# A change to a kernel

A Trainium2 kernel in raw Bass. Each change is traced through the code before it is run; then its result is given, and at the end why.

## The inputs

From the reference program:

~~~python
D_MODEL = 2048
BATCH = 1
SEQ = 256
DEPTH = 1
RET_HEADS = 4
RET_QK_DIM = 64
RET_V_DIM = 128
RET_WIDTH = RET_HEADS * RET_V_DIM
RET_CHUNK = 128
RET_COLS = 2 * RET_HEADS * RET_QK_DIM + 2 * RET_WIDTH
RWKV_HEADS = 8
RWKV_HEAD_DIM = 64
RWKV_WIDTH = RWKV_HEADS * RWKV_HEAD_DIM
RWKV_DECAY_RANK = 96
RWKV_A_RANK = 96
RWKV_GATE_RANK = 256
RWKV_GN_EPS = 64e-5
RWKV_COLS = 3 * RWKV_WIDTH + RWKV_DECAY_RANK + RWKV_A_RANK + RWKV_GATE_RANK
MOBA_HEADS = 8
MOBA_HEAD_DIM = 128
MOBA_WIDTH = MOBA_HEADS * MOBA_HEAD_DIM
MOBA_BLOCK = 256
MOBA_TOPK = 3
MOBA_Q_CHUNK = 32
MOBA_COLS = 3 * MOBA_WIDTH
NEG_INF = -1e30
MIX_WIDTH = RET_WIDTH + RWKV_WIDTH + MOBA_WIDTH
IN_COLS = RET_COLS + RWKV_COLS + MOBA_COLS
D_FF = 5632
CONV_WIDTH = 3
NORM_EPS = 1e-6
D_MIX = D_MODEL
D_FOURIER = D_MIX // 2
N_FOURIER_GROUPS = 4
FOURIER_GROUP = D_FOURIER // N_FOURIER_GROUPS
D_MLSTM = D_MIX - D_FOURIER
N_MLSTM_HEADS = 4
HEAD_V = D_MLSTM // N_MLSTM_HEADS
HEAD_QK = HEAD_V // 2
def setup_inputs(seed=0):
    out = dict(first_inputs(seed))
    for name, value in second_inputs(seed + 1).items():
        if name != "x":
            out[name + "_2"] = value
    return out
def setup_inputs(seed=0):
    import zlib
    import numpy as np
    out = dict(_drawn_inputs(seed))
    spreads = {}
    factors = {'rwkv_w_up': 8.0,
     'rwkv_a0': 8.0,
     'rwkv_k_k': 8.0,
     'rwkv_k_a': 8.0,
     'rwkv_ln_w': 8.0,
     'rwkv_ln_b': 8.0,
     'ffn_conv_b': 8.0,
     'norm_mix': 3.687,
     'norm_ffn': 3.528,
     'norm1_w_2': 8.0,
     'mlstm_norm_w_2': 28.191,
     'norm2_w_2': 8.0,
     'b_conv_2': 8.0,
     'norm_f_w_2': 7.708}
    for name, (base, spread) in spreads.items():
        noise = np.random.default_rng([zlib.crc32(name.encode()), seed]).standard_normal(out[name].shape)
        drawn = base * np.exp(spread * noise) if base else spread * noise
        out[name] = __import__('jax').numpy.asarray(drawn.astype(out[name].dtype))
    for name, factor in factors.items():
        out[name] = (out[name] * factor).astype(out[name].dtype)
    return out
~~~

## The kernel

This version passes the check below. Parts that the changes do not touch are left out, as marked.

~~~python
from contextlib import ExitStack, contextmanager
import numpy as np
import concourse.bass as bass
from concourse import mybir
F32 = mybir.dt.float32
F32R = mybir.dt.float32r
ALU = mybir.AluOpType
ACT = mybir.ActivationFunctionType
AX_X = mybir.AxisListType.X
P = 128
S = 256
D = 2048
# ... lines 13 to 34 left out
for _name, _n in [("c", 32), ("bada", 192), ("norm_mix", 16), ("norm_ffn", 16), ("norm_final", 16),
                  ("norm1", 16), ("norm2", 16), ("norm_f", 16), ("mu", 16), ("w0", 4), ("a0", 4),
                  ("k_k", 4), ("k_a", 4), ("r_k", 4), ("ln_w", 4), ("ln_b", 4), ("mlstm_norm", 8),
                  ("bgates", 16)]:
    COLS[_name] = _at
    _at += _n
# ... lines 41 to 48 stand in the diff
NTABS = _at
N_KEPT = TABS["id64"][0] + TABS["id64"][1]
START_UNITS = 16
START_PAIRS = 4
SPOTS1 = (32, 36, 40, 44, 48, 52, 56, 60, 64, 68, 72, 76, 80, 84, 88, 92, 104)
# ... lines 54 to 64 left out
    at = {}
# ... lines 66 to 77 left out
    at = {}
# ... lines 79 to 91 left out
def tables():
    t = np.zeros((P, NTABS), np.float32)
    def put(name, a):
        at, n = TABS[name]
        t[:, at:at + n] = np.asarray(a, np.float64).reshape(P, n)
    i = np.arange(P)
    row, col = i[:, None], i[None, :]
    same64 = row // 64 == col // 64
# ... lines 100 to 108 stand in the diff
    j = np.arange(S)[None, :]
    dist = (P + row) - j
    put("alibi", np.where(dist >= 0, -dist.astype(np.float64), -1e30))
    put("mfwd", np.where(dist >= 0, 0.0, -1e30))
    put("mbwd", np.where(j >= row, 0.0, -1e30))
    log_g = np.log1p(-np.exp2(-5.0 - np.arange(4)))
    q = np.arange(S)[None, :] - row
    put("retdecay", np.stack([np.where(q >= 0, np.exp(log_g[h] * np.maximum(q, 0)), 0.0) / 8.0
                              for h in range(4)], 1))
    put("tri", row <= col)
# ... lines 119 to 121 left out
    put("dft", cs.reshape(2, P, 512).transpose(1, 0, 2))
# ... lines 123 to 125 left out
        self.n, self.i, self.per, self.last = {}, None, {}, None
    def up(self, sem):
        self.n[sem] = self.n.get(sem, 0) + 1
        v = self.n[sem]
        self.last = (sem, v if self.i is None else v + self.per.get(sem, 0) * self.i)
        return sem, 1
    @contextmanager
    def loop(self, eng, count, per):
        before = dict(self.n)
# ... lines 135 to 137 left out
        for sem in set(self.n) | set(per):
# ... lines 139 to 141 left out
        self.i, self.per, self.last = None, {}, None
class Semaphores:
    def __init__(self, nc, ctx):
        def new(name):
            return ctx.enter_context(nc.semaphore(name))
# ... lines 147 to 149 left out
        self.step = new("step")
# ... lines 151 to 162 left out
        self.chain = new("chain")
# ... lines 164 to 169 left out
        self.d_done = new("d_done")
# ... lines 171 to 179 left out
        self.f_out = new("f_out")
        self.fh = new("fh")
# ... lines 182 to 196 left out
        self.h_out = new("h_out")
# ... lines 198 to 213 left out
        self.l2v = new("l2v")
# ... lines 215 to 221 left out
        self.masked = new("masked")
# ... lines 223 to 234 left out
        self.mt = new("mt")
        self.mt_turned = new("mt_turned")
        self.mu1_ready = new("mu1_ready")
        self.norm_dve = new("norm_dve")
        self.norm_pe = new("norm_pe")
# ... lines 240 to 246 stand in the diff
        self.ret_out = new("ret_out")
        self.ret_scores = new("ret_scores")
        self.ret_sd = new("ret_sd")
        self.ret_sq = new("ret_sq")
        self.ret_sum = new("ret_sum")
# ... lines 252 to 259 left out
        self.sc1 = new("sc1")
        self.sc1_out = new("sc1_out")
        self.sc2 = new("sc2")
        self.sc2_out = new("sc2_out")
# ... lines 264 to 267 left out
        self.t_ready = new("t_ready")
# ... lines 269 to 273 left out
        self.tx = new("tx")
        self.u_done = new("u_done")
        self.u_out = new("u_out")
# ... lines 277 to 280 left out
        self.wz = new("wz")
# ... lines 282 to 286 left out
        self.y_out = new("y_out")
# ... lines 288 to 290 left out
def build(nc, wstream, adastream, x_in, cols_in, conv_in, tabs_in, rw_in, wg_in, out):
    ctx = ExitStack()
    with ctx:
        sem = Semaphores(nc, ctx)
# ... lines 295 to 321 left out
        tabs, _ = sb("tabs", [P, N_KEPT])
# ... lines 323 to 334 left out
        psum = ctx.enter_context(nc.psum_tensor("psum", [P, 8, 512], F32))
        bank = [psum[:, b, :] for b in range(8)]
        def tab(name):
            a, n = TABS[name]
            return tabs[:, a:a + n]
        def col(name, i, n=1):
            return cols[:, COLS[name] + i:COLS[name] + i + n]
        ident, ones, blk64 = tab("ident"), tab("ones"), tab("blk64")
        def page(i):
            if i < 15:
                return arena[:, i, :]
            if i < 19:
                return xT[:, 4 * (i - 15):4 * (i - 14), :].rearrange("p a s -> p (a s)")
            return gsf[:, i - 19, :]
        def tiles(i):
            return page(i).rearrange("p (a s) -> p a s", s=S)
        def halves(i):
            return page(i).rearrange("p (a s) -> p a s", s=512)
# ... lines 353 to 358 left out
        def start_u(i):
            return tiles(13 + i % 2)[:, 0:2, :]
        def norm_u(i):
            return tiles(13 + i // 2 % 2)[:, 2 * (i % 2):2 * (i % 2) + 2, :]
        ms_part = page(12)[:, 0:2 * S]
        rstd_w, rstd1_w = bank[6][:, 0:S], bank[6][:, S:2 * S]
        def pair(p):
            return psum[:, 2 * p:2 * p + 2, :].rearrange("p b (h s) -> p (b h) s", s=S)
        def flat(p):
            return psum[:, 2 * p:2 * p + 2, :].rearrange("p b s -> p (b s)")
# ... lines 369 to 380 stand in the diff
        scores = arena[:, 11:13, :].rearrange("p a n -> p (a n)")[:, 0:1536].rearrange("p (h n) -> p h n", n=384)
        mscores = xT[:, 4:12, :].rearrange("p a n -> p (a n)")[:, 0:1536].rearrange("p (h n) -> p h n", n=384)
        decayT = page(19).rearrange("p (h n) -> p h n", n=S)
        alibi = page(20)[:, 0:S]
        MOBA = [(7, 8, 9, 14), (10, 1, 5, 2)]
        MIXED1 = [13, 15, 14, 2]
        def rows(h):
            return slice(64 * h, 64 * h + 64)
        def pe_mix1(pe, st, mm, part, spot):
            def group(g, k0=0, k1=GS, kks=(0, 1)):
                assert st["slabs"] == g * GS + k0, (st["slabs"], g, k0)
                st["slabs"] = g * GS + k1 if kks[-1] == 1 else g * GS + k0
                part(g * GS, pair_of(g), k0, k1, "tok" if g in (G_TV, G_MV0, G_MV1) else None, None, kks)
# ... lines 394 to 396 left out
            def fill(n):
                for _ in range(n):
                    g, k = divmod(halves_done[0], 2 * GS)
                    group(G_TV + g, k // 2, k // 2 + 1, (k % 2,))
                    halves_done[0] += 1
            for e, g in enumerate(LEAVING[:3]):
# ... lines 403 to 433 left out
            for b in range(2):
                ins = mm(bank[4 + b], blk64, halves(11)[:, b, :], True, True)
# ... lines 436 to 440 left out
            for b in range(2):
                ins = mm(bank[4 + b], blk64, halves(13)[:, b, :], True, True)
# ... lines 443 to 447 left out
            for src, ready_ in ((2, sem.bonus_ready), (4, sem.kt_ready), (5, sem.bt_ready), (1, sem.kh_ready)):
                pe.wait_ge(ready_, 1)
                for b in range(2):
# ... lines 451 to 453 left out
                    for j in range(4):
                        ins = nc.tensor.transpose(o[:, j * P:(j + 1) * P], tiles(src)[:, j, b * P:(b + 1) * P], ident)
                        if j == 3:
                            ins.then_inc(sem.turned, 1)
# ... lines 458 to 546 stand in the diff
                if c == 1:
# ... lines 548 to 564 stand in the diff
                ins = mm(bank[4 + b], blk64, halves(15)[:, b, :], True, True)
                if b:
                    ins.then_inc(sem.gn_mean, 1)
            spot()
            fill(2)
            pe.wait_ge(sem.yc_sq, 1)
            for b in range(2):
                ins = mm(bank[4 + b], blk64, halves(4)[:, b, :], True, True)
# ... lines 573 to 575 left out
            for h in range(4):
                o, r, tq = bank[(6, 4, 5, 6)[h]], rows(h % 2), h // 2
                if h == 1:
                    fill(1)
                    pe.wait_ge(sem.gn_ms, 1)
                if h == 3:
                    fill(2)
                    pe.wait_ge(sem.ret_masked, 1)
                mm(o[:, 0:S], tiles(18)[r, 2 + tq, 0:P], tiles(18)[r, tq, :], True)
                mm(o[:, S:S + P], tiles(18)[r, 2 + tq, P:S], tiles(18)[r, tq, P:S], True, True).then_inc(sem.ret_scores, 1)
            fill(1)
            pe.wait_ge(sem.ret_masked, 4)
            for h in range(4):
                o = bank[4 + h // 2][:, (h % 2) * S:(h % 2 + 1) * S]
                mm(o, halves(21)[:, 0, h * P:(h + 1) * P], scores[:, h, 0:S], h % 2 == 0, False)
# ... lines 591 to 601 left out
            def moba_scores(n):
                q, k, _, _ = MOBA[n]
                for h in range(4):
# ... lines 605 to 613 left out
                    mm(o[:, P:P + S], tiles(q)[:, h, P:S], tiles(k)[:, h, :], True, True).then_inc(sem.mo_scores, 1)
# ... lines 615 to 652 left out
        def act_mix1(act, copy, fn, his):
# ... lines 654 to 666 left out
            fn(tiles(3)[:, 0, :], tiles(3)[:, 0, :], ACT.Tanh).then_inc(sem.lora_act, 1)
            fn(halves(3)[:, 1, :], halves(3)[:, 1, :], ACT.Sigmoid).then_inc(sem.lora_act, 1)
# ... lines 669 to 687 left out
            copy(page(6), flat(2)).then_inc(sem.lora_out, 1)
# ... lines 689 to 695 left out
            for n in range(8):
# ... lines 697 to 701 left out
                copy(halves(7 + n // 2)[:, n % 2, :], bank[(6, 4, 5)[n % 3]]).then_inc(sem.turned_out, 1)
# ... lines 703 to 705 left out
                ahead[0] = G_TV * GS + f + 3
            for t in range(4):
                f = 8 * t
                upto(f + 2)
                if t in (1, 2):
# ... lines 711 to 728 stand in the diff
            act.wait_ge(sem.yc, 1)
            fn(page(4), page(15), ACT.Square).then_inc(sem.yc_sq, 1)
            upto(32 + 6)
            act.wait_ge(sem.gn_ms, 1)
            fn(page(4), page(4), ACT.Sqrt).then_inc(sem.gn_sd, 1)
            upto(32 + 8)
            act.wait_ge(sem.ret_values, 1)
            copy(page(13), flat(2))
# ... lines 737 to 751 left out
            def moba_turned(n, h):
                act.wait_ge(sem.mo_turned, 4 * n + h + 1)
                copy(scores[:, h, :], bank[(6, 4, 5, 6)[h]][:, 0:384]).then_inc(sem.mo_pt, 1)
            def moba_out(n):
                act.wait_ge(sem.mo_values, n + 1)
                copy(page(MOBA[n][3]), flat(2)).then_inc(sem.mo_out, 1)
            def mixed_hi(k):
                act.wait_ge(*((sem.ret_out, 1), (sem.rw_out, 1), (sem.mo_out, 1), (sem.mo_out, 2))[k])
                copy(mhi[:, 4 * k:4 * k + 4, :], tiles(MIXED1[k])).then_inc(sem.mix_hi, 1)
# ... lines 761 to 782 left out
        def dve_mix1(dve, at, st, tt, ts, stt, unit_rows):
            V = nc.vector
            ts(mu1[:, 0:16], col("mu", 0, 16), -1.0, 1.0, ALU.mult, ALU.add).then_inc(*at.up(sem.step))
            ts(mu1[:, 16:20], col("k_a", 0, 4), -1.0, 1.0, ALU.mult, ALU.add).then_inc(*at.up(sem.mu1_ready))
            for e, g in enumerate(LEAVING):
# ... lines 788 to 790 left out
                for j in range(4):
                    c = 4 * g + j
                    t = tiles(g)[:, j, :]
                    stt(t[:, 1:S], pair(pair_of(g))[:, j, 0:S - 1], col("mu", c), t[:, 1:S], ALU.mult, ALU.add).then_inc(*at.up(sem.rw_mixed if j == 3 else sem.step))
            unit_rows()
            V.memset(page(12), 1.0).then_inc(*at.up(sem.step))
            one = at.last
            for j in range(4):
                ts(tiles(10)[:, j, :], tiles(1)[:, j, :], col("k_k", j), None, ALU.mult).then_inc(*at.up(sem.kk0 if j == 3 else sem.step))
            dve.wait_ge(*one)
            V.memset(page(12).rearrange("p (c s) -> p c s", s=64)[:, :, 0:1], 0.0).then_inc(*at.up(sem.step))
# ... lines 802 to 804 left out
            V.tensor_tensor_scan(page(7), page(12), page(4), 0.0, ALU.mult, ALU.add).then_inc(*at.up(sem.cl))
            dve.wait_ge(*at.last)
            tt(page(4), page(7), page(4), ALU.subtract).then_inc(*at.up(sem.clx))
            unit_rows()
            dve.wait_ge(sem.lora_out, 2)
            for j in range(4):
                ts(tiles(12)[:, j, :], tiles(5)[:, j, :], col("k_a", j), mu1[:, 16 + j:17 + j], ALU.mult, ALU.add).then_inc(*at.up(sem.step))
# ... lines 812 to 816 left out
            for j in range(4):
                ts(tiles(13)[:, j, :], tiles(13)[:, j, :], col("r_k", j), None, ALU.mult).then_inc(*at.up(sem.rk_ready if j == 3 else sem.step))
# ... lines 819 to 821 left out
            V.tensor_copy(pc[:].rearrange("p (t c) -> p t c", c=4),
                               tiles(8).rearrange("p t (c s) -> p t c s", s=64)[:, :, :, 63]).then_inc(*at.up(sem.cl_used))
            tt(page(0), page(0), page(8), ALU.mult).then_inc(*at.up(sem.rt_ready))
            dve.wait_ge(sem.kk_sd, 1)
            V.reciprocal(page(11), page(11)).then_inc(*at.up(sem.step))
# ... lines 827 to 829 left out
            tt(page(4), page(10), page(4), ALU.mult).then_inc(*at.up(sem.kt_ready))
            dve.wait_ge(sem.bonus_sum, 1)
            tt(page(3), flat(2), page(2), ALU.mult).then_inc(*at.up(sem.bonus_ready))
            tt(page(5), page(5), page(10), ALU.mult).then_inc(*at.up(sem.step))
# ... lines 834 to 868 stand in the diff
                        tt(MT, L1T, level(l + 1), ALU.mult).then_inc(*at.up(sem.mt))
                    if l == 3:
# ... lines 871 to 884 stand in the diff
            dve.wait_ge(sem.h_out, 4)
            decayed(0, HM[:, :, 0, :])
            for c in range(1, 4):
                dve.wait_ge(sem.chain, c)
                for h in range(2):
                    r, ps = rows(h), bank[4 + h][rows(h), :].rearrange("p (k t v) -> p k t v", k=2, v=64)
                    y = tiles(15)[r, :, c * 64:c * 64 + 64]
                    if c == 1 and h == 0:
                        dve.wait_ge(sem.y_out, 4)
                    if c < 3:
                        tt(mstate[r, c % 2, :, :], ps[:, 1, :, :], HM[r, :, c, :], ALU.add).then_inc(*at.up(sem.step))
                    tt(y, ps[:, 0, :, :], y, ALU.add).then_inc(*at.up(sem.y_full if c == 3 and h else sem.step))
                if c < 3:
                    dve.wait_ge(*at.last)
                    decayed(c, mstate[:, c % 2, :, :])
# ... lines 900 to 912 left out
            V.reciprocal(page(4), page(4)).then_inc(*at.up(sem.step))
# ... lines 914 to 917 left out
            def moba_bias(n):
                for h in range(4):
# ... lines 920 to 922 left out
                    stt(mscores[:, h, 0:P], alibi[:, P:S], slope, o[:, 0:P], ALU.mult, ALU.add).then_inc(*at.up(sem.step))
                    stt(mscores[:, h, P:P + S], alibi, slope, o[:, P:P + S], ALU.mult, ALU.add).then_inc(*at.up(sem.mo_biased))
                dve.wait_ge(*at.last)
                V.tensor_reduce(small[:, 0:4], mscores[:, :, 0:P], AX_X, ALU.max).then_inc(*at.up(sem.step))
                V.tensor_reduce(small[:, 4:8], mscores[:, :, P:P + S], AX_X, ALU.max).then_inc(*at.up(sem.step))
                dve.wait_ge(*at.last)
                ts(small[:, 0:8], small[:, 0:8], -1.0, None, ALU.mult).then_inc(*at.up(sem.mo_max))
            def moba_norm(n):
                dve.wait_ge(sem.mo_exp, n + 1)
                V.reciprocal(small[:, 8:16], small[:, 8:16]).then_inc(*at.up(sem.step))
# ... lines 933 to 942 left out
            for j in range(4):
                y = tiles(15)[:, j, :]
                ts(y, y, col("ln_w", j), col("ln_b", j), ALU.mult, ALU.add).then_inc(*at.up(sem.step))
# ... lines 946 to 952 left out
            V.reciprocal(page(0), page(0)).then_inc(*at.up(sem.step))
# ... lines 954 to 963 left out
            for k, pg in enumerate(MIXED1):
                dve.wait_ge(sem.mix_hi, k + 1)
                tt(mlo[:, 4 * k:4 * k + 4, :], tiles(pg), mhi[:, 4 * k:4 * k + 4, :].bitcast(F32),
                   ALU.subtract).then_inc(*at.up(sem.mix_split))
# ... lines 968 to 991 left out
        def pe_mix2(pe, st, mm, part, spot):
# ... lines 993 to 1033 left out
            def head_values(h):
# ... lines 1035 to 1037 left out
                for t in range(2):
                    ch = slice((h % 2) * S + t * P, (h % 2) * S + (t + 1) * P)
# ... lines 1040 to 1140 left out
        def act_mix2(act, copy, fn, his):
# ... lines 1142 to 1149 left out
            def head(h, s):
                if s == 0:
                    act.wait_ge(sem.head_made, h + 1)
                    fn(floor_, bank[6], ACT.Exp).then_inc(sem.floor_made, 1)
                    act.wait_ge(sem.masked, h + 1)
# ... lines 1155 to 1164 left out
            def fourier_a(n):
                for dt in range(2):
# ... lines 1167 to 1169 left out
                    copy(a[:, S:2 * S], bank[4 + dt][:, S:2 * S], scale=-1.0).then_inc(sem.dft_out, 1)
            def fourier_y(n):
                act.wait_ge(sem.dft_done, 3 * n + 3)
                copy(halves(MF[n // 2])[:, n % 2, :], bank[6]).then_inc(sem.dft_out, 1)
            act.wait_ge(sem.tables2_landed, 48)
            copy(wg_hi, small[:]).then_inc(sem.wg_hi, 1)
# ... lines 1176 to 1223 left out
            def mixed_hi(k):
                act.wait_ge(*((sem.dft_out, 6 * k + 6) if k < 2 else (sem.y_gated, k - 1)))
                copy(mhi[:, 4 * k:4 * k + 4, :], tiles(MIXED2[k])).then_inc(sem.mix_hi, 1)
# ... lines 1227 to 1230 left out
        def dve_mix2(dve, at, st, tt, ts, stt, unit_rows, scaled):
            V = nc.vector
            dve.wait_ge(sem.wg_hi, 1)
            tt(wg_lo, small[:], wg_hi.bitcast(F32), ALU.subtract).then_inc(*at.up(sem.wg_ready))
            V.memset(page(22)[:, 0:256], 0.0).then_inc(*at.up(sem.step))
            V.memset(page(21)[:, 512:768], 1.0).then_inc(*at.up(sem.step))
            V.memset(page(21)[:, 768:1024], 0.0).then_inc(*at.up(sem.step))
# ... lines 1238 to 1240 left out
            tt(gate_in, bank[5][:, 0:32].rearrange("p (b c) -> p b c", c=16),
               col("bgates", 0, 16).unsqueeze(1).broadcast_to([P, 2, 16]), ALU.add).then_inc(*at.up(sem.step))
# ... lines 1243 to 1247 left out
            stt(f_abs, f_min, 2.0, gate_in[:, :, 8:16], ALU.mult, ALU.subtract).then_inc(*at.up(sem.f_abs))
            dve.wait_ge(sem.f_ln, 1)
            tt(gate_tok[:, 1].rearrange("p b (d x) -> p b d x", d=2)[:, :, :, 0:4],
               f_min.rearrange("p b (d x) -> p b d x", d=2), f_abs.rearrange("p b (d x) -> p b d x", d=2),
               ALU.subtract).then_inc(*at.up(sem.gt_ready))
# ... lines 1253 to 1255 left out
            V.tensor_tensor_scan(row_b[BOTH], one, gf[BOTH], 0.0, ALU.mult, ALU.add).then_inc(*at.up(sem.step))
            dve.wait_ge(*at.last)
            tt(row_b[BWD], row_b[BWD], gf[BWD], ALU.subtract).then_inc(*at.up(sem.step))
            tt(row_c[FWD], gi[FWD], row_b[FWD], ALU.subtract).then_inc(*at.up(sem.step))
# ... lines 1260 to 1262 left out
            V.tensor_tensor_scan(row_m[FWD], zero, row_c[FWD], -3e38, ALU.add, ALU.max).then_inc(*at.up(sem.step))
            V.tensor_copy(row_m[BWD], row_c[BWD]).then_inc(*at.up(sem.step))
# ... lines 1265 to 1269 left out
            stt(row_s[FWD], row_b[FWD], -1.0, row_m[FWD], ALU.mult, ALU.subtract).then_inc(*at.up(sem.step))
            tt(row_s[BWD], row_b[BWD], row_m[BWD], ALU.subtract).then_inc(*at.up(sem.step))
# ... lines 1272 to 1280 left out
            def head(h, s):
                if s == 0:
# ... lines 1283 to 1285 left out
                    V.tensor_copy(pf0[:, P:S], m[:, P:S]).then_inc(*at.up(sem.step))
                    tt(pf1, m[:, P:S], mask_f[:, 0:P], ALU.add).then_inc(*at.up(sem.step))
                    tt(pb0, m[:, S:S + P], mask_b[:, P:S], ALU.add).then_inc(*at.up(sem.step))
                    tt(pb1, m[:, S:2 * S], mask_b, ALU.add).then_inc(*at.up(sem.masked))
# ... lines 1290 to 1292 left out
                if s == 1:
# ... lines 1294 to 1299 left out
                    V.reciprocal(inv, inv).then_inc(*at.up(sem.step))
# ... lines 1301 to 1306 left out
                if s == 3:
# ... lines 1308 to 1310 left out
                    V.reciprocal(hrms, hrms).then_inc(*at.up(sem.step))
                    dve.wait_ge(*at.last)
                    for t in range(2):
                        stt(tiles(MY[h // 2])[:, 2 * (h % 2) + t, :], bank[4][:, t * S:(t + 1) * S],
                            col("mlstm_norm", 2 * h + t), hrms, ALU.mult, ALU.mult).then_inc(*at.up(sem.m_out if t else sem.step))
            def mixed_lo(k):
                dve.wait_ge(sem.mix_hi, 4 + k + 1)
                tt(mlo[:, 4 * k:4 * k + 4, :], tiles(MIXED2[k]), mhi[:, 4 * k:4 * k + 4, :].bitcast(F32),
                   ALU.subtract).then_inc(*at.up(sem.mix_split))
# ... lines 1320 to 1340 left out
        def _(sp):
# ... lines 1342 to 1412 left out
            sp.dma_start(tabs[:], tabs_in[:, 0:N_KEPT]).then_inc(sem.tabs_landed, 16)
# ... lines 1414 to 1457 left out
        def _(pool):
            def stretch(n0, n1, step):
                with pool.Fori(0, (n1 - n0) // RING) as i:
                    for q in range(0, RING, step):
                        pool.wait_ge(sem.hi_ready, n0 + q + 1 + RING * i)
                        nc.gpsimd.tensor_tensor(wlo[:, q, :], raw[:, q, :], whi[:, q, :].bitcast(F32),
                                                     ALU.subtract).then_inc(sem.lo_ready, 1)
# ... lines 1465 to 1467 left out
        def _(act):
            def copy(out_, in_, scale=1.0):
                return nc.scalar.activation(out_, in_, ACT.Copy, scale=scale)
            def fn(out_, in_, f, **kw):
                return nc.scalar.activation(out_, in_, f, **kw)
            def hi(n, per=0, i=0):
# ... lines 1474 to 1479 left out
                copy(whi[:, q, :], raw[:, q, :]).then_inc(sem.hi_ready, 1)
# ... lines 1481 to 1518 left out
            def gs_hi(n0, b, kk):
# ... lines 1520 to 1523 left out
                copy(gshi[:, kk % 2, :, :], gT[:, 4 * kc:4 * kc + 4, :]).then_inc(sem.gs_hi, 1)
# ... lines 1525 to 1561 left out
            def down(n0, b, more):
                def gs(kk):
                    gs_hi(n0, b, kk)
                for half in range(2):
                    kk0 = NFF * half
                    if half == 1:
                        for g, p in enumerate((1, 0)):
                            act.wait_ge(sem.slab_used, n0 + DOWN_HALF - 2 + 2 * g)
                            copy(page(11 + g), flat(p)).then_inc(sem.down_out, 1)
                        gs(kk0 + 1)
                    his(n0 + 4 * kk0 + 3, n0 + 4 * kk0 + 7)
                    with act.Fori(0, 4) as i:
                        for s in range(2):
# ... lines 1575 to 1578 left out
                            copy(gshi[:, kk % 2, :, :], gT[:, bass.ds(4 * (kk % NFF) + 8 * i, 4), :]).then_inc(sem.gs_hi, 1)
# ... lines 1580 to 1591 left out
                copy(page(11), flat(2)).then_inc(sem.down_out, 1)
                his(end, end + 3)
                for tb in range(2):
# ... lines 1595 to 1598 left out
                    copy(halves(12)[:, tb, :], bank[2 + tb]).then_inc(sem.down_out, 1)
            act.wait_ge(sem.cols_landed, 16)
            fn(cact[:], col("c", 0, 32), ACT.Silu).then_inc(sem.cact_ready, 1)
            root(0)
            his(0, 2)
            for i in range(GS):
                act.wait_ge(sem.u_ready, i + 1)
                copy(hhi[:, 2 * i:2 * i + 2, :], start_u(i)).then_inc(sem.h_hi, 1)
# ... lines 1607 to 1618 left out
        def _(pe):
            st = {"free": {0: None, 1: None}, "finished": 0}
            def mm(o, lhsT, rhs, start, stop=True):
                return nc.tensor.matmul(o, lhsT, rhs, start=start, stop=stop, skip_group_check=True)
# ... lines 1623 to 1714 left out
            def sums(N, k):
                pe.wait_ge(sem.sq_ready, 4 * NORMS[N] + k + 1)
                for j in range(4):
# ... lines 1718 to 1720 left out
                    else:
                        rows = slice(32 * j, 32 * j + 32)
# ... lines 1723 to 1754 left out
            def up(n0, b, h0, segments):
                done = 0
                gb = NFF * b
                def body(t, i, per, units):
                    for half in range(2):
                        p = 1 - half
                        free = (sem.free_val, sem.free_gate)[half]
                        if i is None and t == 0:
                            pe.wait_ge(*st["free"][p])
                        else:
                            pe.wait_ge(free, gb + t + (0 if i is None else i))
                        for k in range(GS):
                            if units == 1 and half == 1 and k == 2:
                                finish(0, per, 0 if i is None else i)
                            if i is None and t == 0 and half == 0:
                                pe.wait_ge(sem.h_ready, h0 + k + 1)
                            slab(n0 + 2 * GS * t + half * GS + k, p, mhi[:, 2 * k:2 * k + 2, :],
                                 mlo[:, 2 * k:2 * k + 2, :], k == 0, k == GS - 1, 2 * GS * per, 0 if i is None else i)
                        if units == 2:
                            finish(0, units * per, 0 if i is None else i)
                for turns, units in segments:
                    if done == 0:
                        body(0, None, 0, units)
                        done, turns = 1, turns - 1
                    before = st["finished"]
                    with pe.Fori(0, turns) as i:
                        body(done, i, 1, units)
                    st["finished"] = before + units * turns
                    done += turns
# ... lines 1784 to 1883 left out
        def _(dve):
            at = Count()
            V = nc.vector
            st = {"unit": 0}
            def tt(o, a, b, op_):
                return V.tensor_tensor(o, a, b, op_)
# ... lines 1890 to 1901 left out
            def rows(u, b=0):
                dve.wait_ge(sem.ada_rows, rows_made(u))
                if u > 1:
                    dve.wait_ge(sem.ada_sum, u - (u < START_UNITS))
                V.tensor_copy(acc[:, b, 0, :], bank[6 + u % 2 if u < START_UNITS else 7][:, 0:256]
                              ).then_inc(*at.up(sem.acc_ready))
            def taken(u0, u1):
                tt(modc[:, 2 * u0:2 * u1], bank[7][:, sums_at + 2 * u0:sums_at + 2 * u1],
                   col("bada", 2 * u0, 2 * (u1 - u0)), ALU.add).then_inc(*at.up(sem.sums_taken))
            def sums_of(i):
                return bank[7][:, i * 256:(i + 1) * 256]
            def products(kts, src, base, c0, used_at=None):
                marks = st["marks"]
                for kt in kts:
# ... lines 1916 to 1918 left out
                    signal = sem.ada_used if kt == used_at else sem.step
# ... lines 1920 to 1974 left out
            def modulated(N, h0, gain, u0, up_at=None):
# ... lines 1976 to 1980 left out
                made = at.last
# ... lines 1982 to 2028 left out
            def gs_lo(b, kk, per=0, i=0):
                kc = kk % NFF
                dve.wait_ge(sem.gs_hi, 2 * NFF * b + kk + 1 + per * i)
                src = gT[:, 4 * kc:4 * kc + 4, :] if not per else gT[:, bass.ds(4 * kc + 8 * i, 4), :]
# ... lines 2033 to 2222 left out
def lay_out(inp):
# ... lines 2224 to 2244 left out
    def conv(cw, cb, order):
        rows = np.stack([cw[order[0]], cw[order[1]], cw[order[2]], cb])
# ... lines 2247 to 2264 left out
    out = nc.dram_tensor("y_out", (P, KT, S), F32, kind="ExternalOutput").ap()
# ... lines 2266 to 2269 left out
~~~

## The check

Each version is built for the chip and then run in the instruction-level simulator with its race detector on. The run must end, and the outputs must be finite and agree with the reference within bounds. A version can fail by a data race, a semaphore race, a deadlock, NaN or inf, wrong values, a read of memory that it has not written, or a refusal by the build. The simulator fills memory that was never written with NaN and refuses most reads of bytes that still belong to an earlier tile.

## Change 1, to the kernel above

~~~diff
--- before.py
+++ after.py
@@ -41,8 +41,8 @@
 NCOLS = _at
 TABS = {}
 _at = 0
-for _name, _n in [("ident", 128), ("ones", 128), ("blk64", 128), ("strict", 128), ("incl", 128),
-                  ("levels", 6 * 128), ("sel", 4), ("id64", 64), ("alibi", 256), ("retdecay", 4 * 256),
+for _name, _n in [("ident", 128), ("ones", 128), ("blk64", 128), ("strict", 64), ("incl", 64),
+                  ("levels", 6 * 64), ("sel", 4), ("id64", 64), ("alibi", 256), ("retdecay", 4 * 256),
                   ("mfwd", 256), ("mbwd", 256), ("tri", 128), ("dft", 1024)]:
     TABS[_name] = (_at, _n)
     _at += _n
@@ -100,9 +100,10 @@
     put("ident", np.eye(P))
     put("ones", np.ones((P, P)))
     put("blk64", same64)
-    put("strict", same64 & (row < col))
-    put("incl", same64 & (row <= col))
-    put("levels", np.stack([(row // (2 << l) == col // (2 << l)) & (row // (1 << l) < col // (1 << l))
+    r64, c64 = row % 64, col[:, :64]
+    put("strict", r64 < c64)
+    put("incl", r64 <= c64)
+    put("levels", np.stack([(r64 // (2 << l) == c64 // (2 << l)) & (r64 // (1 << l) < c64 // (1 << l))
                             for l in range(6)], 1))
     put("sel", np.repeat(row % 32 == 0, 4, 1))
     put("id64", np.concatenate([np.eye(64), np.eye(64)]))
@@ -240,7 +241,6 @@
         self.out_landed = new("out_landed")
         self.p_exp = new("p_exp")
         self.p_made = new("p_made")
-        self.qy = new("qy")
         self.qy_add = new("qy_add")
         self.ret_masked = new("ret_masked")
         self.ret_ms = new("ret_ms")
@@ -369,12 +369,17 @@
         block = ctx.enter_context(nc.Block())
         def quarter(pg, h):
             return page(pg)[:, 512 * h:512 * h + 512].rearrange("p (m t) -> p m t", t=P)
-        L1T, MT = quarter(13, 0), quarter(13, 1)
-        G1T, G2T = quarter(14, 0), quarter(14, 1)
-        TM, TT = quarter(11, 0), quarter(11, 1)
-        UM, XM = quarter(12, 0), quarter(12, 1)
+        def eighth(pg, h):
+            return page(pg)[:, 256 * h:256 * h + 256].rearrange("p (m t) -> p m t", t=64)
+        L1T, MT = eighth(13, 0), eighth(13, 1)
+        G1T, G2T = eighth(14, 0), eighth(14, 1)
+        TM, TT = eighth(11, 0), eighth(11, 1)
+        TMTT = page(11)[:, 0:512]
+        UM, L2T = eighth(12, 0), eighth(12, 1)
+        XM = quarter(12, 1)
         WZ = quarter(2, 0)
-        L2T = MT
+        def parts_of(n):
+            return psum[:, 5:7, n * P:(n + 1) * P].rearrange("p c (b j) -> p c b j", b=2)
         mstate = page(2)[:, 512:1024].rearrange("p (b t v) -> p b t v", b=2, v=64)
         FT = page(16).rearrange("p (t c j) -> p t c j", t=4, c=4)
         HM = page(17).rearrange("p (t c v) -> p t c v", t=4, c=4)
@@ -458,89 +463,90 @@
                     turned += 1
             pe.wait_ge(sem.rt_ready, 1)
             pe.wait_ge(sem.turned_out, 8)
+            def blocks(o, w, l, r):
+                for m in range(4):
+                    for c in range(2):
+                        ins = mm(o[rows(c), m * w:(m + 1) * w], l[rows(c), m, :], r[rows(c), m, :], True, True)
+                return ins
             for t in range(4):
-                def scores_of(src, banks, signal):
-                    for h in range(2):
-                        for kind, right in enumerate((4, 0)):
-                            for b in range(2):
-                                tok = slice(b * P, (b + 1) * P)
-                                ins = mm(banks[h][:, kind * S + b * P:kind * S + (b + 1) * P],
-                                   tiles(src)[rows(h), t, tok], tiles(right)[rows(h), t, tok], True, True)
-                                if h and kind and b:
-                                    ins.then_inc(signal, 1)
+                def scores_of(src, o, h, signal):
+                    for kind, right in enumerate((4, 0)):
+                        for b in range(2):
+                            for c in range(2):
+                                tok = slice(b * P + 64 * c, b * P + 64 * c + 64)
+                                at = kind * P + b * 64
+                                ins = mm(o[rows(c), at:at + 64], tiles(src)[rows(h), t, tok],
+                                         tiles(right)[rows(h), t, tok], True, True)
+                    if signal:
+                        ins.then_inc(signal, 1)
                 if t:
                     pe.wait_ge(sem.qy_add, t)
                     pe.wait_ge(sem.h_out, t)
                     pe.wait_ge(sem.f_out, t)
-                scores_of(5, (bank[4], bank[5]), sem.sc1)
+                scores_of(5, bank[4], 0, None)
+                scores_of(5, bank[5], 1, sem.sc1)
+                scores_of(1, bank[6], 0, sem.sc2)
+                fill(1)
+                pe.wait_ge(sem.sc2, 2 * t + 1)
+                scores_of(1, bank[6][:, S:2 * S], 1, sem.sc2)
                 fill(1)
                 pe.wait_ge(sem.sc1_out, t + 1)
-                scores_of(1, (bank[6], bank[4]), sem.sc2)
+                pe.wait_ge(sem.mt, 6 * t + 1)
+                for m in range(4):
+                    for c in range(2):
+                        ins = mm(bank[5][rows(c), m * 64:(m + 1) * 64], MT[rows(c), m, :], tab("ident")[rows(c), rows(c)],
+                                 True, True)
+                ins.then_inc(sem.mt_turned, 1)
                 fill(1)
                 pe.wait_ge(sem.sc2_out, t + 1)
                 for m in range(4):
                     b, h = divmod(m, 2)
-                    ins = mm(bank[5][:, m * 64:(m + 1) * 64], L2T[:, m, :],
-                       halves(7)[:, b, t * P + h * 64:t * P + h * 64 + 64], True, True)
-                    if m == 3:
-                        ins.then_inc(sem.l2v, 1)
-                fill(1)
-                pe.wait_ge(sem.mt, 6 * t + 1)
-                for m in range(4):
-                    ins = nc.tensor.transpose(bank[6][:, m * P:(m + 1) * P], MT[:, m, :], ident)
-                    if m == 3:
-                        ins.then_inc(sem.mt_turned, 1)
+                    for c in range(2):
+                        ins = mm(bank[6][rows(c), m * 64:(m + 1) * 64], L2T[rows(c), m, :],
+                                 halves(7)[rows(c), b, t * P + h * 64:t * P + h * 64 + 64], True, True)
+                ins.then_inc(sem.l2v, 1)
                 fill(1)
                 for l in range(1, 6):
                     pe.wait_ge(sem.mt, 6 * t + l + 1)
                     pe.wait_ge(sem.t_ready, 6 * t + l)
-                    for m in range(4):
-                        ins = mm(bank[4][:, m * P:(m + 1) * P], MT[:, m, :], TM[:, m, :], True, True)
-                        if m == 3:
-                            ins.then_inc(sem.u_done, 1)
+                    blocks(bank[4], 64, MT, TM).then_inc(sem.u_done, 1)
                     fill(1)
                     pe.wait_ge(sem.u_out, 5 * t + l)
                     if l < 5:
-                        for m in range(4):
-                            mm(bank[5][:, m * P:(m + 1) * P], TT[:, m, :], UM[:, m, :], True, True)
-                    for m in range(4):
-                        ins = mm(bank[6][:, m * P:(m + 1) * P], UM[:, m, :], TT[:, m, :], True, True)
-                        if m == 3:
-                            ins.then_inc(sem.d_done, 1)
+                        blocks(bank[5], 64, TT, UM)
+                    blocks(bank[5][:, 256:512], 64, UM, TT).then_inc(sem.d_done, 1)
                     fill(1)
                     if l == 2:
                         spot()
                 fill(1)
                 pe.wait_ge(sem.t_ready, 6 * t + 6)
                 pe.wait_ge(sem.x_made, t + 1)
-                for m in range(4):
-                    ins = mm(bank[4][:, m * P:(m + 1) * P], TT[:, m, :], XM[:, m, :], True, True)
-                    if m == 3:
-                        ins.then_inc(sem.tx, 1)
+                blocks(bank[4], P, TT, XM).then_inc(sem.tx, 1)
                 fill(1)
                 pe.wait_ge(sem.wz, t + 1)
-                for h in range(2):
-                    for b in range(2):
-                        m = 2 * b + h
-                        vt = halves(7)[:, b, t * P + h * 64:t * P + h * 64 + 64]
-                        mm(bank[5][rows(h), b * P:(b + 1) * P], WZ[:, m, 0:64], G1T[:, m, :], b == 0)
-                        mm(bank[5][rows(h), S + b * P:S + (b + 1) * P], WZ[:, m, 64:128], G1T[:, m, :], False, False)
-                        ins = mm(bank[5][rows(h), S + b * P:S + (b + 1) * P], vt, G2T[:, m, :], False, True)
-                        if h and b:
-                            ins.then_inc(sem.qy, 1)
-                for cc in range(2):
-                    o = bank[(6, 4)[cc]]
-                    r = rows(cc)
-                    for h in range(2):
-                        for b in range(2):
-                            m = 2 * b + h
-                            ch = slice(t * P + h * 64, t * P + h * 64 + 64)
-                            bt, kh, vt = (halves(pg)[r, b, ch] for pg in (9, 10, 7))
-                            mm(o[rows(h), b * 64:b * 64 + 64], WZ[r, m, 0:64], bt, b == 0)
-                            mm(o[rows(h), P + b * 64:P + b * 64 + 64], bt, WZ[r, m, 64:128], False, False)
-                            ins = mm(o[rows(h), P + b * 64:P + b * 64 + 64], kh, vt, False, True)
-                            if cc and h and b:
-                                ins.then_inc(sem.fh, 1)
+                for b in range(2):
+                    for k in range(6):
+                        for swap in range(2):
+                            for h in range(2):
+                                m, c = 2 * b + h, h ^ swap
+                                o, r = bank[5 + c][rows(h), :], rows(c)
+                                ch = slice(t * P + h * 64, t * P + h * 64 + 64)
+                                bt, kh, vt = (halves(pg)[r, b, ch] for pg in (9, 10, 7))
+                                q, y, f, hm = (o[:, n * P + b * 64:n * P + b * 64 + 64] for n in range(4))
+                                wz, zz = WZ[r, m, 0:64], WZ[r, m, 64:128]
+                                if k == 0:
+                                    ins = mm(q, wz, G1T[r, m, :], b == 0)
+                                elif k == 1:
+                                    ins = mm(y, zz, G1T[r, m, :], False, False)
+                                elif k == 2:
+                                    ins = mm(y, vt, G2T[r, m, :], False, True)
+                                elif k == 3:
+                                    ins = mm(f, wz, bt, False)
+                                elif k == 4:
+                                    ins = mm(hm, bt, zz, False, False)
+                                else:
+                                    ins = mm(hm, kh, vt, False, True)
+                ins.then_inc(sem.fh, 1)
                 spot()
             for c in range(1, 4):
                 pe.wait_ge(sem.m_ready, c)
@@ -548,17 +554,19 @@
                     pe.wait_ge(sem.qy_add, 4)
                     pe.wait_ge(sem.h_out, 4)
                     pe.wait_ge(sem.f_out, 4)
-                for h in range(2):
-                    for t in range(4):
+                for t in range(4):
+                    for h in range(2):
                         m = mstate[rows(h), (c - 1) % 2, t, :]
                         ins = mm(bank[4 + h][rows(h), t * 64:t * 64 + 64], m,
                            tiles(0)[rows(h), t, c * 64:c * 64 + 64], True, True)
-                        if c == 3 and h and t == 3:
+                    if c == 3 and t == 3:
+                        ins.then_inc(sem.chain, 1)
+                    if c < 3:
+                        for h in range(2):
+                            m = mstate[rows(h), (c - 1) % 2, t, :]
+                            ins = mm(bank[4 + h][rows(h), S + t * 64:S + t * 64 + 64], FT[rows(h), t, c, :], m, True, True)
+                        if t == 3:
                             ins.then_inc(sem.chain, 1)
-                        if c < 3:
-                            ins = mm(bank[4 + h][rows(h), S + t * 64:S + t * 64 + 64], FT[rows(h), t, c, :], m, True, True)
-                            if h and t == 3:
-                                ins.then_inc(sem.chain, 1)
                 fill((3, 3, 2)[c - 1])
             pe.wait_ge(sem.y_full, 1)
             for b in range(2):
@@ -711,18 +719,14 @@
                     kept(*((G_TV, 21), (G_TG, 22, ACT.Silu))[t - 1])
                 for l in range(1, 6):
                     act.wait_ge(sem.u_done, 5 * t + l)
-                    copy(UM, bank[4].rearrange("p (m t) -> p m t", t=P)).then_inc(sem.u_out, 1)
+                    copy(UM, bank[4][:, 0:256].rearrange("p (m t) -> p m t", t=64)).then_inc(sem.u_out, 1)
                     upto(f + 2 + l)
                 act.wait_ge(sem.tx, t + 1)
                 copy(WZ, bank[4].rearrange("p (m t) -> p m t", t=P), scale=-1.0).then_inc(sem.wz, 1)
                 upto(f + 8)
-                act.wait_ge(sem.qy, t + 1)
-                copy(tiles(15)[:, t, :], bank[5][:, S:2 * S]).then_inc(sem.y_out, 1)
                 act.wait_ge(sem.fh, t + 1)
-                for cc in range(2):
-                    ins = copy(HM[:, t, cc::2, :], bank[(6, 4)[cc]][:, P:2 * P].rearrange("p (b v) -> p b v", v=64))
-                    if cc:
-                        ins.then_inc(sem.h_out, 1)
+                copy(tiles(15)[:, t, :].rearrange("p (b c j) -> p c b j", b=2, c=2), parts_of(1)).then_inc(sem.y_out, 1)
+                copy(HM[:, t, :, :].rearrange("p (b c) v -> p c b v", c=2), parts_of(3)).then_inc(sem.h_out, 1)
             kept(G_MQ0, 7, scale=P ** -0.5)
             kept(G_MK0, 8)
             upto(32 + 5)
@@ -834,35 +838,36 @@
             dve.wait_ge(*at.last)
             tt(page(5), page(5), page(9), ALU.mult).then_inc(*at.up(sem.bt_ready))
             tt(page(1), page(1), page(9), ALU.mult).then_inc(*at.up(sem.kh_ready))
-            def masked(h, o, src, mask):
-                return tt(o.rearrange("p (b h) t -> p b h t", h=2)[:, :, h, :],
-                          src.rearrange("p (b t) -> p b t", t=P),
-                          tab(mask).unsqueeze(1).broadcast_to([P, 2, P]), ALU.mult)
+            def masked(o, src, mask):
+                return tt(o.rearrange("p (b h) t -> p h b t", h=2), src.rearrange("p h (b t) -> p h b t", b=2),
+                          tab(mask).unsqueeze(1).unsqueeze(1).broadcast_to([P, 2, 2, 64]), ALU.mult)
             def level(l):
-                return tabs[:, TABS["levels"][0] + l * P:TABS["levels"][0] + (l + 1) * P
-                            ].unsqueeze(1).broadcast_to([P, 4, P])
-            eye = ident.unsqueeze(1).broadcast_to([P, 4, P])
+                return tabs[:, TABS["levels"][0] + l * 64:TABS["levels"][0] + (l + 1) * 64
+                            ].unsqueeze(1).broadcast_to([P, 4, 64])
+            eye = tab("id64").unsqueeze(1).broadcast_to([P, 4, 64])
             for t in range(4):
                 unit_rows()
                 dve.wait_ge(sem.sc1, t + 1)
-                for h in range(2):
-                    masked(h, L1T, bank[4 + h][:, 0:S], "strict").then_inc(*at.up(sem.step))
-                    masked(h, G1T, bank[4 + h][:, S:2 * S], "incl").then_inc(*at.up(sem.sc1_out if h else sem.step))
-                dve.wait_ge(sem.sc2, t + 1)
-                for h, bk in ((0, bank[6]), (1, bank[4])):
-                    masked(h, L2T, bk[:, 0:S], "strict").then_inc(*at.up(sem.step))
-                    masked(h, G2T, bk[:, S:2 * S], "incl").then_inc(*at.up(sem.sc2_out if h else sem.step))
+                masked(L1T, psum[:, 4:6, 0:P], "strict").then_inc(*at.up(sem.step))
+                dve.wait_ge(*at.last)
+                tt(MT, L1T, level(0), ALU.mult).then_inc(*at.up(sem.mt))
+                made = at.last
+                masked(G1T, psum[:, 4:6, P:2 * P], "incl").then_inc(*at.up(sem.sc1_out))
+                dve.wait_ge(*made)
+                tt(TT, eye, MT, ALU.subtract).then_inc(*at.up(sem.step))
+                made = at.last
+                dve.wait_ge(sem.sc2, 2 * t + 2)
+                sc2 = bank[6].rearrange("p (h n) -> p h n", h=2)
+                masked(L2T, sc2[:, :, 0:P], "strict").then_inc(*at.up(sem.step))
+                masked(G2T, sc2[:, :, P:2 * P], "incl").then_inc(*at.up(sem.sc2_out))
+                dve.wait_ge(sem.mt_turned, t + 1)
+                tt(TM, eye, bank[5][:, 0:256].rearrange("p (m t) -> p m t", t=64), ALU.subtract).then_inc(*at.up(sem.t_ready))
+                dve.wait_ge(*made)
+                tt(MT, L1T, level(1), ALU.mult).then_inc(*at.up(sem.mt))
                 dve.wait_ge(sem.l2v, t + 1)
-                V.tensor_copy(XM[:, :, 64:128], bank[5][:, 0:S].rearrange("p (m v) -> p m v", v=64)).then_inc(*at.up(sem.step))
+                V.tensor_copy(XM[:, :, 64:128], bank[6][:, 0:S].rearrange("p (m v) -> p m v", v=64)).then_inc(*at.up(sem.step))
                 V.tensor_copy(XM[:, :, 0:64].rearrange("p (b h) v -> p b h v", h=2),
                                    halves(8)[:, :, t * P:(t + 1) * P].rearrange("p b (h v) -> p b h v", h=2)).then_inc(*at.up(sem.x_made))
-                tt(MT, L1T, level(0), ALU.mult).then_inc(*at.up(sem.mt))
-                dve.wait_ge(*at.last)
-                tt(TT, eye, MT, ALU.subtract).then_inc(*at.up(sem.step))
-                dve.wait_ge(sem.mt_turned, t + 1)
-                tt(TM, eye, bank[6].rearrange("p (m t) -> p m t", t=P), ALU.subtract).then_inc(*at.up(sem.t_ready))
-                dve.wait_ge(*at.last)
-                tt(MT, L1T, level(1), ALU.mult).then_inc(*at.up(sem.mt))
                 for l in range(1, 6):
                     dve.wait_ge(sem.u_done, 5 * t + l)
                     if l < 5:
@@ -871,14 +876,14 @@
                         unit_rows()
                     dve.wait_ge(sem.d_done, 5 * t + l)
                     if l < 5:
-                        tt(TM, TM, bank[5].rearrange("p (m t) -> p m t", t=P), ALU.subtract).then_inc(*at.up(sem.step))
-                    tt(TT, TT, bank[6].rearrange("p (m t) -> p m t", t=P), ALU.subtract).then_inc(*at.up(sem.t_ready))
-                dve.wait_ge(sem.y_out, t + 1)
-                tt(tiles(0)[:, t, :], tiles(0)[:, t, :], bank[5][:, 0:S], ALU.add).then_inc(*at.up(sem.qy_add))
+                        tt(TMTT, TMTT, bank[5], ALU.subtract).then_inc(*at.up(sem.t_ready))
+                    else:
+                        tt(TMTT[:, 256:512], TMTT[:, 256:512], bank[5][:, 256:512], ALU.subtract).then_inc(*at.up(sem.t_ready))
                 dve.wait_ge(sem.h_out, t + 1)
-                for cc in range(2):
-                    tt(FT[:, t, cc::2, :], bank[(6, 4)[cc]][:, 0:P].rearrange("p (b j) -> p b j", j=64),
-                       tab("id64").unsqueeze(1).broadcast_to([P, 2, 64]), ALU.add).then_inc(*at.up(sem.f_out if cc else sem.step))
+                q = tiles(0)[:, t, :].rearrange("p (b c j) -> p c b j", b=2, c=2)
+                tt(q, q, parts_of(0), ALU.add).then_inc(*at.up(sem.qy_add))
+                tt(FT[:, t, :, :].rearrange("p (b c) j -> p c b j", c=2), parts_of(2),
+                   tab("id64").unsqueeze(1).unsqueeze(1).broadcast_to([P, 2, 2, 64]), ALU.add).then_inc(*at.up(sem.f_out))
             pcv = pc[:].rearrange("p (t c) -> p t c", c=4)
             def decayed(c, src):
                 tt(mstate[:, c % 2, :, :], src, pcv[:, :, c:c + 1].broadcast_to([P, 4, 64]), ALU.mult).then_inc(*at.up(sem.m_ready))
~~~

### Trace

1. Hunks in order.
 - Tables: `strict` and `incl` shrink to 64 columns, `levels` to 6*64.
 - `tables()`: masks become chunk-local, from `r64`, `c64`.
 - Semaphore `qy` is removed.
 - Views: `L1T, MT, G1T, G2T, TM, TT, UM, L2T` become 256-column eighths of pages 13, 14, 11, 12; `TMTT` and `parts_of` are added.
 - PE: scores, turn, `l2v`, solve and output matmuls work on 64x64 blocks in banks 4 to 6; `sc2` rises twice per trip.
 - PE chain: the t and h loops swap.
 - ACT: copies of `UM`, y and `HM` are reshaped; `qy` goes.
 - DVE: masks, solve and `FT` are rewritten.

2. Do the tables fill the declared widths? `r64` is [128,1] and `c64` is [1,64], so `strict` is [128,64]. `levels` stacks six into [128,6,64], 384 columns. `level(l)` steps 64. `eye` now comes from `id64`, two stacked 64x64 identities, and `N_KEPT` ends at `id64`, so the `tabs` DMA brings it. Both chunk halves get the mask that the old block-diagonal table gave them.

3. Do the new views overlap? Page 12: `UM` 0:256, `L2T` 256:512, `XM` 512:1024. Page 11: `TM` 0:256, `TT` 256:512, and `TMTT` is exactly those two. `L2T` no longer aliases `MT`, which matters because `MT` is now written before `L2T`. The views are disjoint.

4. Scores, layout. `scores_of` writes `o[rows(c), at:at+64]` with `at = kind*P + b*64`. Kind 1, b=1 ends at 256. `masked(L1T, psum[:, 4:6, 0:P], "strict")` reads (h, b, t), with h as the bank, into `(b h) t`, so m=2b+h. For `sc2`, bank 6 splits into two 256-column halves, and h=1 was written at `S:2*S`. Every byte read was written. The output has three free dims (h, b, t), and the Trainium skill on scalar operands and state names `s3s3d3_tt` as three 3-D patterns. The printed `XM` copy is also written with three free dims. With one PSUM input and one SBUF input, the operands are legal.

5. Row tiles in one bank. Matmuls of row tile h write both `rows(c)` quadrant pairs. The Trainium skill's PSUM page says that two TensorE writes from different row tiles of one tiling mode into one bank × quadrant collide. Source 5 puts h=0 in bank 4 and h=1 in bank 5. Source 1 puts both in bank 6, but `pe.wait_ge(sem.sc2, 2 * t + 1)` stands between them. At t=0 the values are 1 then 2; at t=3 they are 7 then 8, and DVE waits `2 * t + 2`. The DVE wait needs both halves, so no early read follows.

6. Do the `blocks` matmuls collide? For c=0, input rows and output are 0-63; for c=1 both are 64-127. They share a bank, never a quadrant. AWS's quoted sentence forbids different row tiles in one bank, yet it lets different column tiles share a bank, and here both differ. The measured collision was on one bank × quadrant. This remains the point of least certainty, without a printed line showing a fault.

7. Changes of row tile across stages. Bank 5 rows 0-63 are written by row tile 1 (scores), then by row tile 0 (turn); `sc1_out` separates them. Bank 6 goes from scores to `l2v` across `sc2_out`. In the final stage `bank[5 + c]` is fed only by row tile c. Earlier bank 5 writes were finished at `t_ready` 6t+6, and bank 6 ones at `x_made`. Within that stage each bank has one row tile.

8. Accumulation bits in the final stage. At b=0, k=0 the four (h, c) pairs each start their own bank × quadrants: (5, low), (6, high), (6, low), (5, high). All later groups use start False, on disjoint columns `n*P + b*64`, so they overwrite first. y adds k=1 and 2; hm adds k=4 and 5. No later start clears an open sum. `parts_of(n)` reads c as the bank and b as the column half; `(b c j)` puts chunk 2b+c where the old `cc::2` did. All 512 columns of both banks are written.

9. DVE order at t=0. `L1T` is written, `at.last` waited, `MT` written (mt=1), `G1T` raises `sc1_out`, then `made` is waited and `TT` written. PE turns `MT` into bank 5 after `sc1_out` and mt 1. DVE writes `L2T` and `G2T`, waits `mt_turned`, writes `TM` (t_ready=1), waits for `TT`, and only then overwrites `MT` with level 1 (mt=2). Both readers of the old `MT` are covered. The turn is a matmul against `ident[rows(c), rows(c)]`, giving each block's transpose.

10. Solve loop. At l=1, PE waits mt 2 and t_ready 1, writes bank 4, ACT copies 256 columns into `UM`, and PE writes both halves of bank 5. DVE waits `d_done` and subtracts the whole bank from `TMTT`; t_ready becomes 2. Could DVE read `TM` before it is written? `d_done` 1 follows the PE wait on t_ready 1, and `TT` was waited through `made`. At l=3, the bank 5 rewrite needs t_ready 6t+3, raised after the preceding DVE read. At l=5 only the upper half is written and read; t_ready is 6t+6. `mt` counts 1+1+4=6 per trip, matching `6 * t + l + 1`.

11. Waits that went with `qy`: ACT now waits `fh`, raised by the last matmul, and matmuls complete in program order. ACT reads `parts_of(1)` and `parts_of(3)`, raising `y_out` then `h_out`; DVE waits `h_out` before touching banks 5 and 6. DVE dropped its `y_out` wait, but `h_out` comes later on ACT's FIFO. PE's next trip waits `qy_add`, `h_out` and `f_out`, so ACT, DVE and PE do not meet there.

12. Next-trip overwrites. `G1T`, `TT`, `G2T` and `XM` are rewritten after `sc1` or `sc2` of the new trip, which PE issues after its old reads. `WZ` and `UM` are rewritten after `tx` and `u_done` likewise.

13. Deadlock? PE reaches `sc2` twice with only its own wait between. DVE emits `sc2_out` before waiting `mt_turned`, and PE emits `mt_turned` before needing `sc2_out`. Then `l2v` follows. Fills per trip stay 16 (4+10+2), four before the first `u_done`, as ACT's `upto(f + 2)` expects. `unit_rows` and `spot` keep their places. No cycle appears.

14. Chain: swapped loops keep h in `bank[4 + h]`, row tile h, each matmul its own group. For c=1 and 2 `chain` rises on the last `FT` matmul, for c=3 on the last y matmul: once per c.

15. Weighing: layouts, counts and reuse agree, and no fault was found. The riskiest access is the second `sc2` matmul set, row tile 1 into bank 6, closed by `pe.wait_ge(sem.sc2, 2 * t + 1)`; diagonal tiles sharing a bank leave a small doubt about a bank conflict. The forecast is a pass.

Verdict before the run: it passes the check (chance of passing: 83 in 100).

### Result

The version passed the check. It also gave the right result on a Trainium2 chip.

## Why change 1 passed

A near version failed with a data race:

~~~text
PsumBankConflict: PSUM bank conflict (core 0): DVE READ(psum) and the earlier Activation READ(psum) both use PSUM bank 5, partitions 0-31, and nothing orders them: the earlier instruction is Activation instruction #114 and engine DVE is only synchronized with Activation instructions through #113.
Prior Instruction I-2353 : ACT Activation out=[dt.float32@xT_71_set+2048:[[4096, 128], [64, 2], [128, 2], [1, 64]]] in=[dt.float32@psum_set+2944:[[4096, 128], [512, 2], [1, 128]], 0, 1, 0] func=ActivationFunctionType.Copy  update:S[h_out]++1
[cut]
~~~

From that version to this one:

~~~diff
--- before.py
+++ after.py
@@ -880,5 +880,5 @@
                     else:
                         tt(TMTT[:, 256:512], TMTT[:, 256:512], bank[5][:, 256:512], ALU.subtract).then_inc(*at.up(sem.t_ready))
-                dve.wait_ge(sem.y_out, t + 1)
+                dve.wait_ge(sem.h_out, t + 1)
                 q = tiles(0)[:, t, :].rearrange("p (b c j) -> p c b j", b=2, c=2)
                 tt(q, q, parts_of(0), ALU.add).then_inc(*at.up(sem.qy_add))
~~~

The easiest place to break is the end of each trip. The change moves all four outputs into banks 5 and 6: `parts_of(n)` spans `psum[:, 5:7, ...]`, so y, `HM`, q and f share both banks. ACT reads them twice: `parts_of(1)` raises `y_out`, then `parts_of(3)` raises `h_out`. DVE then reads `parts_of(0)` and `parts_of(2)`.

The line that holds it is `dve.wait_ge(sem.h_out, t + 1)` ahead of the q add. ACT is strict FIFO, so the second copy's increment also covers the first.

The near version waited `y_out` there. Its message names I-2353, an ACT Copy that updates `h_out` and reads from offset 2944 = 5*512 + 384, which is `parts_of(3)`. DVE was synchronized only through #113, likely the y copy. The message does not print the DVE instruction; it is likely the q add, the first read after the changed wait. The columns differ (0:128 against 384:512), but the deciding rule, in the message and on the Trainium skill's PSUM page, is bank × quadrant, ScalarE reads against VectorE reads included.

In the old kernel `y_out` was enough for that add: ACT read only y from bank 5, and `HM` came from banks 6 and 4.

The trace in hindsight. Step 11 decided it: it places both ACT copies before DVE's reads and closes on the `h_out` wait, "DVE waits `h_out` before touching banks 5 and 6". That is exactly the line the near version lacked. Step 13's "only its own wait between" passes over the `fill(1)` that also stands between the two `sc2` sets; the pass shows no deadlock from it.

Recounted and correct: `sc2` 1, 2 and 7, 8; `mt` 6 per trip; `t_ready` 1+5 = 6; fills 4+10+2 = 16. Step 13's "as ACT's `upto(f + 2)` expects" rests partly on left-out lines.

Step 15 named the second `sc2` set as riskiest; that wait matters, but its removal is not run. Step 6's doubt, diagonal 64-row tiles sharing a bank in different quadrants, is settled for this kernel by the right result on the chip.

To carry over. When a change gathers several PSUM outputs into the same banks and two engines evacuate them, check that the second engine waits for the first engine's last read of those banks, even where both only read and their columns differ.
